# A change to a kernel

A Trainium2 kernel in raw Bass. Each change is traced through the code before it is run; then its result is given, and at the end why.

## The inputs

From the reference program:

~~~python
D_MODEL = 2048
BATCH = 1
SEQ = 256
DEPTH = 2
CHUNK = 64
Q_BLOCK = 128
MLA_HEADS = 8
MLA_Q_RANK = 512
MLA_KV_RANK = 512
MLA_NOPE = 128
MLA_ROPE = 64
MLA_V = 128
ROPE_THETA = 10000.0
GLA_HEADS = 4
GLA_DK = 128
GLA_DV = 256
GLA_GATE_RANK = 16
GLA_GATE_NORM = 16.0
SGU_BLOCK = 128
SGU_DFF = 2 * D_MODEL
SGU_HALF = SGU_DFF // 2
SGU_GROUPS = 16
SGU_GROUP_DIM = SGU_HALF // SGU_GROUPS
N_EXPERTS = 16
N_GROUPS = 4
EXPERTS_PER_GROUP = N_EXPERTS // N_GROUPS
GROUP_SCORE_K = 2
TOP_K = 2
D_EXPERT = 512
ALPHA = (2.0 * DEPTH) ** 0.25
BETA = (8.0 * DEPTH) ** -0.25
EPS = 1e-6
N_EVEN = (DEPTH + 1) // 2
N_ODD = DEPTH // 2
EVEN_WIDTHS = (MLA_Q_RANK, MLA_KV_RANK, MLA_ROPE,
               GLA_HEADS * GLA_DK, GLA_HEADS * GLA_DK, GLA_HEADS * GLA_DV,
               GLA_GATE_RANK, GLA_HEADS * GLA_DV)
EVEN_SPLITS = tuple(int(c) for c in np.cumsum(EVEN_WIDTHS)[:-1])
EVEN_IN = int(sum(EVEN_WIDTHS))
MIX_WIDTH = MLA_HEADS * MLA_V + GLA_HEADS * GLA_DV
~~~

The reference program's inputs, by name, type and shape:

~~~text
x: float32 [1, 256, 2048]
positions: int32 [1, 256]
ev_w_in: float32 [1, 2048, 4176]
ev_q_norm: float32 [1, 512]
ev_kv_norm: float32 [1, 512]
ev_w_uq: float32 [1, 512, 8, 192]
ev_w_ukv: float32 [1, 512, 8, 256]
ev_w_gk2: float32 [1, 16, 512]
ev_b_gk2: float32 [1, 512]
ev_gla_norm: float32 [1, 256]
ev_w_out: float32 [1, 2048, 2048]
od_w_in: float32 [1, 2048, 4096]
od_sgu_ln_g: float32 [1, 2048]
od_sgu_ln_b: float32 [1, 2048]
od_w_s: float32 [1, 16, 128, 128]
od_b_s: float32 [1, 16, 128]
od_w_out: float32 [1, 2048, 2048]
ln_mix_g: float32 [2, 2048]
ln_mix_b: float32 [2, 2048]
ln_ffn_g: float32 [2, 2048]
ln_ffn_b: float32 [2, 2048]
router_w: float32 [2048, 16]
router_b: float32 [16]
moe_w_gate: float32 [2, 16, 2048, 512]
moe_w_up: float32 [2, 16, 2048, 512]
moe_w_down: float32 [2, 16, 512, 2048]
~~~

## The kernel

This version passes the check below. Parts that the changes do not touch are left out, as marked.

~~~python
from contextlib import ExitStack
import numpy as np
import concourse.bass as bass
from concourse import mybir
ALU = mybir.AluOpType
ACT = mybir.ActivationFunctionType
AX_X = mybir.AxisListType.X
F32 = mybir.dt.float32
F32R = mybir.dt.float32r
I32 = mybir.dt.int32
P = 128
D = 2048
SEQ = 256
TT = SEQ // P
KT = D // P
NB = 512
NBLK = D // NB
DEPTH = 2
CHUNK = 64
HEADS, NOPE, ROPE, VD = 8, 128, 64, 128
HALF = ROPE // 2
RANK = 512
GH, GDK, GDV, GRANK = 4, 128, 256, 16
W_IN = 4096
CQ, CKV, GQ, GK, GV, GO = 0, 512, 1024, 1536, 2048, 3072
TAIL = ROPE + GRANK
GROUPS = 16
NEXP, NGRP, EPG, DEXP = 16, 4, 4, 512
CAP = 64
NQUAD = NEXP // 4
ROUNDS = SEQ // CAP
# ... lines 32 to 52 left out
N_ATT_BLOCKS = 2
PER_QUAD = 12 * 4
T_IN0, T_OUT0, T_IN1, T_OUT1 = range(0, 32, 8)
def is_wide(layer, q, e):
    return layer == 1 and isinstance(q, int) and 4 * q + e == WIDE
def fills(Q):
    return 8 * Q + (8 if isinstance(Q, int) and Q > NQUAD + WIDE_Q else 0)
def outs(Q):
    return 4 * Q + (4 if isinstance(Q, int) and Q > NQUAD + WIDE_Q else 0)
def ring():
    seen, group, before = [0, 0, 0], [], []
    for sb in range(SB_END):
        if sb < SB_OUT0:
            g = sb % 2
        elif SB_MOE0 <= sb < SB_IN1:
            g = (sb - SB_MOE0) % 3
        elif sb >= SB_MOE1:
            g = (sb - SB_MOE1) % 3
        else:
            g = (sb - SB_OUT0) % 2 if sb < SB_MOE0 else (sb - SB_IN1) % 2
        if sb == SB_OUT0:
            seen[0] += N_ATT_BLOCKS
        group.append(g)
        before.append(seen[g])
        seen[g] += 1
    return group, before
GROUP, LANDED = ring()
def landed_before(sb, j):
    moe = sum(SB_MOE0 <= k < SB_IN1 and GROUP[k] == GROUP[sb] for k in range(sb))
# ... lines 82 to 87 stand in the diff
def dense(sb):
    return sb if sb < SB_MOE0 else sb - 3 * NEXP
POOL_BLOCK = SB_IN1
def low_count(sb, j):
    return 4 * (dense(sb) - (1 if sb > POOL_BLOCK else 0)) + j + 1
OVER_PE = ([("xg", q) for q in range(8)] + ["slots"] + [("gu", j) for j in range(4)] + ["turned"]
           + [(w, p) for p in range(2) for w in ("down", "sum")])
OVER_ACT = [("xg", q) for q in range(8)] + ["slots", "gu_out", "silu"] + [("y", p) for p in range(2)]
OVER_DVE = ["ranked", "placed", "weight", "product"] + [(w, p) for p in range(2) for w in ("y", "sum")]
CONST = {}
_at = 0
for _n, _w in [("ident", P), ("lower", P), ("ones", P), ("suffix", P), ("chunk_of", 2), ("iota0", P),
               ("inv_freq", HALF), ("fold", NEXP), ("before", EPG * EPG), ("sixteen", NEXP), ("quarters", 2 * MORE), ("number", NEXP), ("late", NEXP)]:
    CONST[_n] = (_at, _at + _w)
    _at += _w
CW = _at
def constants():
    c = np.zeros((P, CW), np.float32)
    i = np.arange(P)
    def put(name, value):
        a, b = CONST[name]
        c[:, a:b] = value
    put("ident", np.eye(P))
    put("lower", i[:, None] < i[None, :])
    put("ones", 1.0)
    same = (i[:, None] // CHUNK) == (i[None, :] // CHUNK)
    put("suffix", ((i[:, None] > i[None, :]) & same) / 16.0)
    put("chunk_of", ((i[:, None] // CHUNK) == np.arange(2)[None, :]) / 16.0)
    put("iota0", i[None, :])
    put("inv_freq", (np.float32(1) / (10000.0 ** (np.arange(0, ROPE, 2) / ROPE)).astype(np.float32))[None, :])
    put("fold", (i % 32)[:, None] == np.arange(NEXP)[None, :])
    k = np.arange(EPG)
    put("before", np.where(k[None, :] < k[:, None], 0.0, TINY).reshape(1, -1))
    put("quarters", ((i % 64)[:, None] == np.arange(2 * MORE)[None, :]))
    put("number", np.arange(NEXP)[None, :])
    put("late", (np.arange(NEXP) >= 4)[None, :])
    put("sixteen", (NEXP - np.arange(NEXP))[None, :])
    return c
FILLS = (
    [("gqT", t, "a") for t in range(TT)]
    + [("cqT", t, "v") for t in range(TT)] + [("ckvT", t, "v") for t in range(TT)]
    + [("krT", 0, "a")]
    + [("z", t, "v") for t in range(TT)]
    + [("qr", t, "v") for t in range(TT)]
    + [("qn", i, "a") for i in range(4)]
# ... lines 133 to 139 stand in the diff
    + [("pT", i, "a") for i in range(6)]
    + [("o", i, "v") for i in range(4)]
)
def bank_of(k):
    return (k + 2) % 8
FILL_AT = {(n, i): k for k, (n, i, _) in enumerate(FILLS)}
EMPTIED = {}
for _who in "av":
    for _k, (_n, _i, _w) in enumerate([f for f in FILLS if f[2] == _who]):
        EMPTIED[(_n, _i)] = (_who, _k + 1)
def build(nc, A, out):
    with ExitStack() as ctx:
        def sem(name):
            return ctx.enter_context(nc.semaphore(name))
        at = [0]
        def sb(name, shape, dt=F32, offset=None):
            size = 4 * int(np.prod(shape[1:]))
            if offset is None:
                offset = at[0]
                at[0] += (size + 31) // 32 * 32
            return nc.alloc_sbuf_tensor_at(name, shape, dt, offset=base + offset)
        base = (nc.sbuf_base + 63) // 64 * 64
        w_land = sb("w_land", [P, 8, 4 * NB])
        w_lo = sb("w_lo", [P, 8, 4 * NB], F32R, offset=0)
        split_at = at[0] // 2
        w_hi = sb("w_hi", [P, 4, 4 * NB], F32R)
        w_all = sb("w_all", [P, 12, 4 * NB], offset=0)
        X = sb("X", [P, TT, D])
        t_at = at[0]
        T_hi = sb("T_hi", [P, KT * SEQ], F32R)
        T_lo = sb("T_lo", [P, KT * SEQ], F32R)
        rows_at = at[0]
        rows = sb("rows", [P, NBLK, 2, NB])
        x0T = sb("x0T", [P, KT, SEQ], offset=rows_at)
# ... lines 174 to 177 left out
        gnorm = sb("gnorm", [P, GDV])
# ... lines 179 to 188 left out
        def cst(name, n=P):
            a, b = CONST[name]
            return const[0:n, a:b]
        ident = cst("ident")
        H = sb("H", [P, TT, W_IN], offset=b_at)
        r_at = b_at + TT * W_IN * 4
        cosT = sb("cosT", [P, TT, HALF], offset=r_at)
        sinT = sb("sinT", [P, TT, HALF], offset=r_at + 256)
        ropet = sb("ropet", [P, 4, TT, HALF], offset=r_at + 512)
        posi = sb("posi", [P, TT], I32, offset=r_at + 1536)
        posf = sb("posf", [P, TT], offset=r_at + 1568)
        kr_rot = sb("kr_rot", [P, TT, ROPE], offset=r_at + 2624)
        st_at = r_at + 3136
        att = sb("att", [P, 96], offset=st_at)
        tailT = sb("tailT", [TAIL, SEQ], offset=st_at + 384)
        squares = sb("squares", [P, 2, RANK], offset=st_at + 384 + 4 * SEQ)
        o = [split_at]
        def over(name, shape, where=o):
            t = sb(name, shape, offset=where[0])
            where[0] += 4 * int(np.prod(shape[1:]))
            return t
        sc_at = o[0]
        S0 = over("S0", [P, HEADS, P])
        S1 = over("S1", [P, HEADS, SEQ])
        pT0 = over("pT0", [P, HEADS, P])
        pT1 = over("pT1", [P, HEADS, TT, P])
        states = sb("states", [P, GH, 4, GDV], offset=sc_at)
        qrr = over("qrr", [P, TT, HEADS, ROPE])
# ... lines 217 to 223 stand in the diff
        cqT = over("cqT", [P, 4, SEQ], o2)
        ckvT = over("ckvT", [P, 4, SEQ], o2)
        gqT = over("gqT", [P, GH, SEQ], o2)
# ... lines 227 to 233 stand in the diff
        assert o2[0] <= t_at + 2 * 4 * KT * SEQ
        o3 = [b_at]
        def moe_buf(name, shape, dt=F32):
            t = sb(name, shape, dt, offset=o3[0])
            o3[0] += (4 * int(np.prod(shape[1:])) + 31) // 32 * 32
            return t
        xg = sb("xg", [P, KT, 4 * CAP], offset=rows_at)
        gu_s = moe_buf("gu_s", [P, DEXP])
        gu_x = moe_buf("gu_x", [P, DEXP])
        gsil = moe_buf("gsil", [P, 4, ALL])
        hT_even, hT_odd = moe_buf("hT_even", [P, 4, ALL]), moe_buf("hT_odd", [P, 4, CAP])
        hT = (hT_even, hT_odd)
        xg_x = moe_buf("xg_x", [P, KT, MORE])
        y_hi = moe_buf("y_hi", [P, 2, NB], F32R)
        y_lo = moe_buf("y_lo", [P, 2, NB], F32R)
        rt = moe_buf("rt", [P, 2, 4, SEQ])
        early = sb("early", [P, 2, 4 * NB], offset=o3[0] - 4 * 2 * 4 * NB)
        place_r = moe_buf("place_r", [P, TT, 4, 2, CAP], F32R)
        placeT = moe_buf("placeT", [P, 2, SEQ], F32R)
        ident_r = moe_buf("ident_r", [P, P], F32R)
        route = moe_buf("route", [P, 16, TT, NEXP])
        rank = moe_buf("rank", [P, TT, NEXP])
        comb = moe_buf("comb", [P, TT, NEXP])
        rank_o = moe_buf("rank_o", [P, TT, NEXP])
        comb_o = moe_buf("comb_o", [P, TT, NEXP])
        number_of = moe_buf("number_of", [P, NEXP], I32)
        hot = moe_buf("hot", [P, 4, NEXP])
        cur = moe_buf("cur", [P, TT, 4])
        weight = moe_buf("weight", [P, 4, TT])
        logitsT = moe_buf("logitsT", [P, SEQ])
        o4 = [b_at]
        UV = over("UV", [P, TT, 2 * D], o4)
        U, V = UV[:, :, 0:D], UV[:, :, D:2 * D]
        ws = over("ws", [P, GROUPS, P], o4)
        bs = over("bs", [GROUPS, P], o4)
        bsT = over("bsT", [P, GROUPS], o4)
        end = max(st_at + 384 + 4 * SEQ + 8 * RANK, o3[0], o4[0])
        assert base + end <= nc.sbuf_usable_end, (base + end, nc.sbuf_usable_end)
# ... lines 272 to 276 left out
        bank = [ctx.enter_context(nc.psum_tensor(f"bank{i}", [P, NB], F32)) for i in range(8)]
# ... lines 278 to 287 left out
        att_filled, att_out_a, att_out_v = sem("att_filled"), sem("att_out_a"), sem("att_out_v")
# ... lines 289 to 313 left out
        over_landed, over_pe, over_act, over_dve = ([sem(f"over{layer}_{n}") for layer in range(DEPTH)]
# ... lines 315 to 390 left out
        def _(sp):
# ... lines 392 to 422 left out
            sp.wait_ge(att_out_v, EMPTIED[("o", 3)][1])
# ... lines 424 to 495 left out
        def _(pool):
            def load_rows(g, b, n):
                if n:
                    pool.wait_ge(rows_used, n)
                for i, v in enumerate((g, b)):
# ... lines 501 to 517 left out
            for dst, src in ((rw[:], A["router_w"]),
# ... lines 519 to 523 left out
                pool.dma_start(dst, src, allow_slow_non_contiguous=True).then_inc(const_in, 16)
# ... lines 525 to 528 left out
            for dst, src in ((rw[:], A["router_w"]), (gb[:], A["mix_gb"][1])):
                pool.dma_start(dst, src).then_inc(const_in, 16)
# ... lines 531 to 538 left out
        def _(pe):
            def three(dst, hi_l, lo_l, hi_r, lo_r, start, stop):
                pe.matmul(dst, hi_l, hi_r, start=start, stop=False)
                pe.matmul(dst, hi_l, lo_r, start=False, stop=False)
                return pe.matmul(dst, lo_l, hi_r, start=False, stop=stop)
            def transposes(t0, q, src, ready):
                for a in range(TT):
# ... lines 546 to 549 left out
                    for c in range(4):
                        ins = pe.transpose(bank[4 + (g + 2) % 4][:, c * P:(c + 1) * P], src(a, 4 * q + c), ident)
# ... lines 552 to 577 left out
            for j in range(4):
                pe.wait_ge(t_low, 2 * j + 2)
                wait_low(pe, 0, j)
                for c in range(4):
                    t = 4 * j + c
                    ins = three(bank[0][0:TAIL, 0:SEQ], hi(j, TAIL)[:, c, :], lo(j, 0, TAIL)[:, c, :], xT_hi[:, t, :],
# ... lines 584 to 588 left out
            for a in range(TT):
                ins = pe.transpose(bank[7][:, a * ROPE:(a + 1) * ROPE], tailT[0:ROPE, a * P:(a + 1) * P],
                                   const[0:ROPE, 0:ROPE])
# ... lines 592 to 598 left out
            pe.wait_ge(gemm_out_v, IN0_FULL - 1)
            gemm_block(IN0_FULL, 0)
            pe.wait_ge(gemm_out_a, IN0_FULL)
            pe.wait_ge(gemm_out_v, IN0_FULL)
            def begin(name, i=0):
                k = FILL_AT[(name, i)]
                if k >= 8:
                    emptied(*FILLS[k - 8][:2])
                return bank[bank_of(k)]
            def emptied(name, i=0):
                who, n = EMPTIED[(name, i)]
                pe.wait_ge(att_out_a if who == "a" else att_out_v, n)
            def end(ins):
                ins.then_inc(att_filled, 1)
            for a in range(TT):
                b = begin("gqT", a)
                for h in range(GH):
                    ins = pe.transpose(b[:, h * P:(h + 1) * P], H[:, a, GQ + h * GDK:GQ + (h + 1) * GDK], ident)
                end(ins)
            for w, (name, c0) in enumerate((("cqT", CQ), ("ckvT", CKV))):
                for a in range(TT):
                    b = begin(name, a)
                    if (w, a) == (1, 1):
                        pe.wait_ge(kr_rotated, 1)
                    pe.wait_ge(c_normed, 2 * w + a + 1)
                    for t in range(4):
                        ins = pe.transpose(b[:, t * P:(t + 1) * P], H[:, a, c0 + t * P:c0 + (t + 1) * P], ident)
                    end(ins)
            b = begin("krT")
# ... lines 628 to 634 stand in the diff
            pe.wait_ge(lr_ready, 1)
            for a in range(TT):
                b = begin("z", a)
                ins = pe.matmul(b[:], lrT[0:GRANK + 1, a * P:(a + 1) * P], w_land[0:GRANK + 1, 0, 0:NB],
                                start=True, stop=True)
                end(ins)
            emptied("cqT", 1)
            pe.wait_ge(landed[0][1], 16 * 6)
            for a in range(TT):
                b = begin("qr", a)
                for c in range(4):
                    ins = pe.matmul(b[:], cqT[:, c, a * P:(a + 1) * P], land(1)[:, c, :], start=c == 0, stop=c == 3)
                end(ins)
            def per_head(name, i, slot, rhs):
                b = begin(name, i)
                for k in range(2):
                    h = (2 * i + k) % 4
                    for c in range(4):
                        ins = pe.matmul(b[:, k * SEQ:(k + 1) * SEQ], land(slot)[:, c, h * P:(h + 1) * P], rhs[:, c, :],
                                        start=c == 0, stop=c == 3)
                end(ins)
            for i in range(4):
                if i % 2 == 0:
                    pe.wait_ge(landed[0][2 + i // 2], 16 * 6)
                per_head("qn", i, 2 + i // 2, cqT)
            for a in range(TT):
                b = begin("suf", a)
                pe.wait_ge(logg_ready, a + 1)
                end(pe.matmul(b[:], cst("suffix"), lg[:, a, :], start=True, stop=True))
            b = begin("dec")
            for a in range(TT):
                for h in range(GH):
                    ins = pe.matmul(b[:, 2 * (TT * h + a):2 * (TT * h + a) + 2], lg[:, a, h * GDK:(h + 1) * GDK],
# ... lines 668 to 692 stand in the diff
            for i in range(4):
                a, q = i // 2, i % 2
                b = begin("ob", i)
                for k in range(2):
                    h = 2 * q + k
                    for cc in range(2):
                        s = slice(a * P + cc * CHUNK, a * P + (cc + 1) * CHUNK)
                        ins = pe.matmul(b[cc * CHUNK:(cc + 1) * CHUNK, k * GDV:(k + 1) * GDV], gqT[:, h, s],
# ... lines 701 to 719 stand in the diff
                    pe.wait_ge(landed[0][2 + half], 16 * 7)
                b = begin("v", i)
                for c in range(4):
                    ins = pe.matmul(b[:], ckvT[:, c, a * P:(a + 1) * P], land(2 + half)[:, c, :],
                                    start=c == 0, stop=c == 3)
                end(ins)
            for i in range(6):
                b = begin("pT", i)
                pe.wait_ge(p_ready, 1 if i < 2 else 2)
                for k in range(4):
                    if i < 2:
                        src = S0[:, 4 * i + k, :]
                    else:
                        m = 4 * (i - 2) + k
                        src = S1[:, m // 2, (m % 2) * P:(m % 2 + 1) * P]
                    ins = pe.transpose(b[:, k * P:(k + 1) * P], src, ident)
                end(ins)
            emptied("pT", 5)
            emptied("v", 3)
            for i in range(4):
                a, q = i // 2, i % 2
                b = begin("o", i)
                for k in range(4):
                    h = 4 * q + k
                    for kb in range(a + 1):
                        pt = pT0[:, h, :] if a == 0 else pT1[:, h, kb, :]
                        ins = pe.matmul(b[:, k * P:(k + 1) * P], pt, vv[:, kb, h * VD:(h + 1) * VD],
                                        start=kb == 0, stop=kb == a)
                end(ins)
            def router_tokens(layer, q, a):
# ... lines 750 to 754 left out
                for c in range(4):
                    t = 4 * q + c
                    ins = pe.transpose(bank[4 + a][:, c * P:(c + 1) * P], X[:, a, t * P:(t + 1) * P], ident)
                ins.then_inc(r_filled, 1)
            def logits(layer, q):
# ... lines 760 to 762 left out
                for c in range(4):
                    t = 4 * q + c
                    ins = pe.matmul(bank[7][RC * c:RC * c + RC, 0:SEQ], rw[:, t, :], rt[:, q % 2, c, :],
# ... lines 766 to 783 left out
            out_projection(0, SB_OUT0, IN0_FULL + 1, T_OUT0,
                           lambda a, t: H[:, a, (GV, 0)[t // 8] + t % 8 * P:(GV, 0)[t // 8] + t % 8 * P + P],
                           lambda q, a: emptied("o", 3 if q >= 2 else 0))
            def route_tokens(layer):
# ... lines 788 to 799 left out
                for a in range(TT):
                    dst = bank[0][:, 64 + 32 * a:64 + 32 * a + NEXP]
                    if a:
                        pe.matmul(dst, cst("ones"), sel[:, 0, :], start=True, stop=False)
                    ins = pe.matmul(dst, cst("lower"), sel[:, a, :], start=a == 0, stop=True)
# ... lines 805 to 808 left out
            def gather(Q, n, qs=range(8), down_rows=None):
                for q in qs:
# ... lines 811 to 816 left out
                    for c in range(2):
                        t = 2 * q + c
                        dst = bank[1 + q % 3][:, c * 4 * CAP:c * 4 * CAP + n * CAP].rearrange("p (e s) -> p e s", e=n)
                        for k in range(2):
                            for a in range(TT):
                                ins = pe.matmul(dst, (x_hi, x_lo)[k][:, a, t * P:(t + 1) * P], place_r[:, a, 0:n, 0, :],
# ... lines 823 to 836 left out
            halves = [slice(0, CAP), slice(CAP, 2 * CAP)]
            def experts(layer):
# ... lines 839 to 841 left out
                def body(q, first, last):
                    Q = NQUAD * layer + q
                    def two_units(pos, dst, cols, start, stop, again=False):
                        pe.wait_ge(*U.landed(q, pos))
                        for c in range(4):
                            for h in range(2):
                                ins = pe.matmul(dst[halves[h], :], cols(c), U.weights(q, pos + h)[:, c, :],
# ... lines 849 to 879 left out
                    def scatter(e, p, final=None):
# ... lines 881 to 885 left out
                        for a in range(TT):
# ... lines 887 to 890 left out
                            for k in range(2):
                                for h in range(2):
                                    rows_h, at_h = (slice(0, ALL), h) if wide else (halves[h], p)
# ... lines 894 to 979 left out
            def overflow(layer):
                P_, A_, V_ = over_pe[layer], over_act[layer], over_dve[layer]
                for r in range(1, ROUNDS):
                    with pe.Fori(0, NEXP) as e:
# ... lines 984 to 1004 left out
                        def two_units(i, dst, cols, first, last):
                            pe.wait_ge(over_landed[layer], 16 * 6 * e + (16 * 6 * NEXP * (r - 1) + 16 * i + 16))
                            for c in range(4):
                                for h in range(2):
                                    w = w_all[:, h, :].rearrange("p (c n) -> p c n", c=4)
                                    ins = pe.matmul(dst[halves[h], :], cols(c), w[:, c, :], start=first and c == 0,
# ... lines 1011 to 1045 left out
            for i in range(4):
                for k in range(4):
                    ins = pe.transpose(bank[4 + i][:, k * P:(k + 1) * P], ws[:, 4 * i + k, :], ident)
# ... lines 1049 to 1075 left out
        def _(act):
            chain = Chain(act, chain_a)
            def split(sb, n=NB, js=range(4), h=None, count=None):
                for j in js:
# ... lines 1080 to 1085 left out
                    act.copy(w_hi[:, j, 0:4 * n], w_land[:, 4 * h + j, 0:4 * n]).then_inc(hi_done, 1)
            def transposed(t0, g):
                q, a = g // 2, g % 2
                act.wait_ge(t_filled, t0 - T_OUT0 + g + 1)
                act.copy(xT_hi[:, 4 * q:4 * q + 4, a * P:(a + 1) * P],
# ... lines 1091 to 1112 left out
            def router_tokens(layer, q):
                for a in range(TT):
                    act.wait_ge(r_filled, 8 * layer + 2 * q + a + 1)
                    act.copy(rt[:, q % 2, :, a * P:(a + 1) * P], bank[4 + a][:].rearrange("p (c s) -> p c s", c=4)) \
                        .then_inc(r_out, 1)
            def out_blocks(layer, sb0):
                split(sb0 + 1)
                for b in range(1, NBLK):
# ... lines 1121 to 1123 left out
                    if b == 1:
                        act.copy(ident_r[:], ident).then_inc(ident_ready, 1)
                    if b + 1 < NBLK:
                        split(sb0 + b + 1, js=[2, 3])
            for j in range(4):
                act.wait_ge(xT_in[j], 16)
                act.copy(xT_hi[:, 4 * j:4 * j + 4, :], x0T[:, 4 * j:4 * j + 4, :]).then_inc(t_high, 2)
                split(0, n=TAIL, js=[j])
            def in0_out(b, half):
                act.wait_ge(used, 4 * b + 4)
                act.copy(H[:, 0, bass.ds((b - 1) * NB, NB)], bank[2 * half][:]).then_inc(gemm_out_a, 1)
            split(1)
            act.wait_ge(used, 4)
            act.copy(tailT[:], bank[0][0:TAIL, 0:SEQ]).then_inc(gemm_out_a, 1)
            with act.Fori(0, IN0_FULL // 2 - 1) as i:
                for p in range(2):
                    split(2 * i + (p + 2), h=p, count=i + 1)
                    in0_out(2 * i + (p + 1), (p + 1) % 2)
            act.wait_ge(gemm_out_v, 3)
            for w in range(2):
                for a in range(TT):
                    ge(act, rms_sq, 2 * w + a - 1)
                    act.activation(squares[:, a, :], H[:, a, w * RANK:(w + 1) * RANK], ACT.Square,
                                   accum_out=att[:, 2 * w + a:2 * w + a + 1]).then_inc(rms_sq, 1)
            act.wait_ge(ident_in, 16)
            act.wait_ge(trig_ready, 1)
            act.activation(sinT[:], ropet[:, 0], ACT.Sin).then_inc(trig_done, 1)
            act.activation(cosT[:], ropet[:, 1], ACT.Sin).then_inc(trig_done, 1)
            split(IN0_FULL)
            in0_out(IN0_FULL - 1, 1)
            act.wait_ge(rms_rec, 1)
            act.activation(att[:, 8:12], att[:, 4:8], ACT.Sqrt).then_inc(rms_root, 1)
            in0_out(IN0_FULL, 0)
            def filled(name, i=0):
                act.wait_ge(att_filled, FILL_AT[(name, i)] + 1)
                return bank[bank_of(FILL_AT[(name, i)])]
            def out_(ins):
                ins.then_inc(att_out_a, 1)
            for a in range(TT):
                b = filled("gqT", a)
                out_(act.mul(gqT[:, :, a * P:(a + 1) * P], b[:].rearrange("p (h s) -> p h s", h=GH), GDK ** -0.5))
# ... lines 1165 to 1171 stand in the diff
                chain.wait()
                chain(act.activation(la[:, a, :], la[:, a, :], ACT.Exp, scale=-1.0))
                chain.wait()
                act.activation(la[:, a, :], la[:, a, :], ACT.Ln, bias=1.0).then_inc(z_soft, 1)
            for i in range(4):
                b = filled("qn", i)
                out_(act.copy(qnT[:, 2 * i:2 * i + 2, :], b[:].rearrange("p (h s) -> p h s", h=2)))
            for a in range(TT):
                b = filled("suf", a)
                out_(act.activation(la[:, a, :], b[:], ACT.Exp))
            b = filled("dec")
            out_(act.activation(dec[:].rearrange("p h c -> p (h c)"), b[:, 0:GH * 4], ACT.Exp))
# ... lines 1184 to 1194 stand in the diff
            for i in range(4):
                b = filled("ob", i)
                a, q = i // 2, i % 2
                for k in range(2):
                    m = GH * a + 2 * q + k
                    ge(act, ob_sq, m - 1)
                    act.activation(lg[:, 0, (m % 2) * GDV:(m % 2 + 1) * GDV], b[:, k * GDV:(k + 1) * GDV], ACT.Square,
                                   accum_out=att[:, 16 + m:17 + m]).then_inc(ob_sq, 1)
                if q:
                    act.wait_ge(ob_rec, a + 1)
                    act.activation(att[:, 32 + GH * a:32 + GH * (a + 1)], att[:, 24 + GH * a:24 + GH * (a + 1)],
# ... lines 1206 to 1215 stand in the diff
                act.activation(S[:], S[:], ACT.Exp).then_inc(p_ready, 1)
                for i in (2 * a, 2 * a + 1):
                    b = filled("v", i)
                    half, ta = i // 2, i % 2
                    out_(act.copy(vv[:, ta, half * NB:(half + 1) * NB], b[:]))
            for i in range(6):
                b = filled("pT", i)
                if i < 2:
                    dst = pT0[:, 4 * i:4 * i + 4, :]
                else:
                    dst = pT1[:, 2 * (i - 2):2 * (i - 2) + 2, :, :].rearrange("p h k s -> p (h k) s")
                out_(act.copy(dst, b[:].rearrange("p (h s) -> p h s", h=4)))
            split(SB_OUT0, js=[0])
            first_block(SB_OUT0, T_OUT0, done=1)
            out_blocks(0, SB_OUT0)
            def tokens_out(Q, wide=False, qs=(0, 2, 4, 6)):
                for t in range(0, KT if wide else 0, 2):
                    act.wait_ge(xg_fill, fills(Q) + t + 1)
                    act.copy(xg[:, t, :].rearrange("p (e s) -> p e s", e=4),
                             bank[1 + t % 3][:].rearrange("p (e k s) -> p e k s", e=4, k=2)[:, :, 0, :])
                    act.copy(xg_x[:, t, :], bank[1 + t % 3][:, CAP:ALL]).then_inc(xg_out_a, 1)
                for q in () if wide else qs:
                    act.wait_ge(xg_fill, fills(Q) + q + 1)
                    act.copy(xg[:, 2 * q:2 * q + 2, :], bank[1 + q % 3][:].rearrange("p (c s) -> p c s", c=2)) \
                        .then_inc(xg_out_a, 1)
            def experts(layer):
                U = Units(layer)
                def body(q, first, last):
                    Q = NQUAD * layer + q
                    def up_gate(pos, e):
                        act.wait_ge(used, U.used(q, pos + 7))
                        ge(act, turned, 4 * Q + e)
                        if is_wide(layer, q, e):
                            act.copy(gu_x[:], bank[1][:])
                        act.copy(gu_s[:], bank[0][:]).then_inc(gu_out, 1)
# ... lines 1251 to 1260 left out
                    def slots(e):
# ... lines 1262 to 1264 left out
                        act.copy(placeT[:, e % 2, :], bank[1][:, 0:SEQ]).then_inc(slots_out, 1)
                    def y_out(pos, e, p):
                        act.wait_ge(used, U.used(q, pos + 2 * p + 1))
                        ge(act, scat_fill, 8 * (4 * Q + e) + (0 if is_wide(layer, q, e - 1) else 4 * p - 4))
                        act.copy(y_hi[:, p, :], bank[2 + p][:]).then_inc(y_hi_done, 1)
                    def down_wide(pos, e, following):
                        for p in range(2):
                            act.wait_ge(used, U.used(q, pos + 2 * p + 1))
                            act.wait_ge(scat_fill, 8 * (4 * Q + e) + 4 * p)
                            for h in range(2):
                                ins = act.copy(y_hi[0:ALL, h, :], bank[2 + h][0:ALL, :])
# ... lines 1276 to 1301 left out
            def overflow(layer):
                P_, A_ = over_pe[layer], over_act[layer]
                for r in range(1, ROUNDS):
                    with act.Fori(0, NEXP) as e:
                        def after(s, steps, name):
                            act.wait_ge(s, len(steps) * e + (len(steps) * NEXP * (r - 1) + steps.index(name) + 1))
                        for q in range(8):
                            after(P_, OVER_PE, ("xg", q))
                            act.copy(xg[:, 2 * q:2 * q + 2, 0:CAP],
                                     bank[1][:, 0:2 * CAP].rearrange("p (c s) -> p c s", c=2)).then_inc(A_, 1)
                        after(P_, OVER_PE, "slots")
                        act.copy(placeT[:, 0, :], bank[1][:, 0:SEQ]).then_inc(A_, 1)
                        after(P_, OVER_PE, ("gu", 3))
                        act.copy(gu_s[:], bank[0][:]).then_inc(A_, 1)
# ... lines 1316 to 1318 left out
                        for p in range(2):
                            after(P_, OVER_PE, ("down", p))
                            act.copy(y_hi[:, p, :], bank[2][:]).then_inc(A_, 1)
            def moe(layer):
                sb0 = (SB_MOE0, SB_MOE1)[layer]
                def high(n):
                    for a in range(TT):
                        act.wait_ge(x_ready, 16 * layer + 2 * n + a + 1)
                        act.copy(x_hi[:, a, n * NB:(n + 1) * NB], X[:, a, n * NB:(n + 1) * NB]).then_inc(x_high, 1)
# ... lines 1328 to 1334 left out
                act.copy(logitsT[:, :], bank[7][:, 0:SEQ]).then_inc(logits_out, 1)
# ... lines 1336 to 1360 left out
            def in1_out(b, half, dst, n):
                act.wait_ge(used, 4 * (SB_IN1 + b) + 4)
                for a in range(TT):
                    act.activation(dst[:, a, bass.ds(n * NB, NB)], bank[2 * half + a][:], ACT.Gelu_apprx_tanh) \
# ... lines 1365 to 1369 left out
            for i in range(4):
                act.wait_ge(sgu_filled, i + 1)
                act.copy(ws[:, 4 * i:4 * i + 4, :], bank[4 + i][:].rearrange("p (g s) -> p g s", g=4)) \
                    .then_inc(wsT_copied, 1)
            for b in range(2, NBLK):
                split(SB_IN1 + b + 1)
                in1_out(b, b % 2, V, b)
                if b == 2:
                    act.wait_ge(sgu_filled, 5)
                    act.copy(bsT[:], bank[4][:, 0:GROUPS]).then_inc(wsT_copied, 1)
# ... lines 1380 to 1389 left out
        def _(dve):
            chain = Chain(dve, chain_v)
            def split(sb, n=NB, js=range(4), h=None):
                if h is None:
                    h, sb = GROUP[sb], dense(sb)
                for j in js:
                    dve.wait_ge(hi_done, 4 * sb + j + 1)
                    w = slice(0, 4 * n)
                    dve.tensor_tensor(w_lo[:, 4 * h + j, w], w_land[:, 4 * h + j, w], w_hi[:, j, w], ALU.subtract) \
                        .then_inc(lo_done_v, 1)
            def transposed(t0, g):
                q, a = g // 2, g % 2
                dve.wait_ge(t_high, t0 + g + 1)
                v = (slice(None), slice(4 * q, 4 * q + 4), slice(a * P, (a + 1) * P))
# ... lines 1404 to 1427 left out
            def gained(k, x, signal, ms, after=lambda m: None):
                for i, m in enumerate([*ms, None]):
# ... lines 1430 to 1445 left out
            for j in range(4):
                dve.wait_ge(t_high, 2 * j + 2)
                v = (slice(None), slice(4 * j, 4 * j + 4))
                dve.tensor_tensor(xT_lo[v], x0T[v], xT_hi[v], ALU.subtract).then_inc(t_low, 2)
                split(0, n=TAIL, js=[j])
            def in0_out(b, half):
                dve.wait_ge(used, 4 * b + 4)
                dve.tensor_copy(H[:, 1, bass.ds((b - 1) * NB, NB)], bank[2 * half + 1][:]).then_inc(gemm_out_v, 1)
# ... lines 1454 to 1471 left out
            for i, part in enumerate((C2PI_A, C2PI_B, C2PI_C)):
# ... lines 1473 to 1494 left out
            for w in range(2):
                for a in range(TT):
                    v = H[:, a, w * RANK:(w + 1) * RANK]
# ... lines 1498 to 1501 left out
            k_raw = bank[7][:, 0:TT * ROPE].rearrange("p (a d) -> p a d", a=TT)
            k1, k2 = k_raw[:, :, 0:HALF], k_raw[:, :, HALF:ROPE]
# ... lines 1504 to 1508 left out
            chain(dve.tensor_tensor(kr_rot[:, :, 0:HALF], ropet[:, 0], ropet[:, 1], ALU.subtract))
            dve.tensor_tensor(kr_rot[:, :, HALF:ROPE], ropet[:, 2], ropet[:, 3], ALU.add).then_inc(kr_rotated, 1)
# ... lines 1511 to 1514 left out
            def filled(name, i=0):
                dve.wait_ge(att_filled, FILL_AT[(name, i)] + 1)
                return bank[bank_of(FILL_AT[(name, i)])]
            def out_(ins):
                ins.then_inc(att_out_v, 1)
            def heads_of(x, n):
                return x.unsqueeze(1).to_broadcast([P, n, x.shape[1]])
            for w, (name, dst) in enumerate((("cqT", cqT), ("ckvT", ckvT))):
                for a in range(TT):
                    b = filled(name, a)
                    out_(dve.tensor_tensor(dst[:, :, a * P:(a + 1) * P], b[:].rearrange("p (c s) -> p c s", c=4),
                                           gains[:, w, :].unsqueeze(2).to_broadcast([P, 4, P]), ALU.mult))
            for a in range(TT):
                b = filled("z", a)
                dve.wait_ge(z_soft, a + 1)
                out_(dve.scalar_tensor_tensor(lg[:, a, :], b[:], 0.0, la[:, a, :], ALU.min, ALU.subtract))
                dve.wait_ge(att_out_v, EMPTIED[("z", a)][1])
                dve.sem_inc(logg_ready, 1)
            for a in range(TT):
                b = filled("qr", a)[:].rearrange("p (h d) -> p h d", h=HEADS)
                q1, q2 = b[:, :, 0:HALF], b[:, :, HALF:ROPE]
                cos, sin = heads_of(cosT[:, a, :], HEADS), heads_of(sinT[:, a, :], HEADS)
                chain(dve.tensor_tensor(rtmp[:, 0], q1, cos, ALU.mult))
                chain(dve.tensor_tensor(rtmp[:, 1], q2, sin, ALU.mult))
                chain.wait()
                chain(dve.tensor_tensor(qrr[:, a, :, 0:HALF], rtmp[:, 0], rtmp[:, 1], ALU.subtract))
                chain.wait()
                chain(dve.tensor_tensor(rtmp[:, 0], q2, cos, ALU.mult))
                out_(dve.tensor_tensor(rtmp[:, 1], q1, sin, ALU.mult))
                chain.wait()
                dve.wait_ge(att_out_v, EMPTIED[("qr", a)][1])
                dve.tensor_tensor(qrr[:, a, :, HALF:ROPE], rtmp[:, 0], rtmp[:, 1], ALU.add).then_inc(qr_rotated, 1)
                dve.wait_ge(qr_rotated, a + 1)
            for a in range(TT):
                dve.wait_ge(att_out_a, EMPTIED[("suf", a)][1])
                dve.tensor_tensor(kdec[:, a, :], H[:, a, GK:GK + GH * GDK], la[:, a, :], ALU.mult) \
                    .then_inc(kdec_ready, 1)
            dve.wait_ge(att_out_a, EMPTIED[("dec", 0)][1])
# ... lines 1553 to 1564 stand in the diff
                    (out_ if k else chain)(ins)
            for a in range(TT):
                dve.wait_ge(go_silu, a + 1)
                v = H[:, a, GO:W_IN].rearrange("p (h d) -> p h d", h=GH)
                chain(dve.tensor_tensor(v, v, heads_of(gnorm[:], GH), ALU.mult))
            for a in range(TT):
                dve.wait_ge(ob_sq, GH * (a + 1))
                m = att[:, 24 + GH * a:24 + GH * (a + 1)]
                chain(dve.tensor_scalar(m, att[:, 16 + GH * a:16 + GH * (a + 1)], 1.0 / GDV, EPS, ALU.mult, ALU.add))
                chain.wait()
                dve.reciprocal(m, m).then_inc(ob_rec, 1)
                dve.wait_ge(ob_root, a + 1)
                for q in range(2):
                    b = filled("ob", 2 * a + q)
                    for k in range(2):
                        h = 2 * q + k
                        ins = dve.scalar_tensor_tensor(
                            H[:, a, GV + h * GDV:GV + (h + 1) * GDV], b[:, k * GDV:(k + 1) * GDV],
                            att[:, 32 + GH * a + h:33 + GH * a + h], H[:, a, GO + h * GDV:GO + (h + 1) * GDV],
                            ALU.mult, ALU.mult)
                        (out_ if k else chain)(ins)
            for a, S in enumerate((S0, S1)):
                keys = P * (a + 1)
                dve.wait_ge(att_out_a, EMPTIED[("s", (1, 5)[a])][1])
                chain(dve.memset(S[0:CHUNK, :, keys - CHUNK:keys], -BIG))
                chain.wait()
                mx = att[:, 40 + HEADS * a:40 + HEADS * (a + 1)]
                chain(dve.tensor_reduce(mx, S[:], AX_X, ALU.max))
                chain.wait()
                dve.tensor_tensor(S[:], S[:], mx.unsqueeze(2).to_broadcast([P, HEADS, keys]), ALU.subtract) \
                    .then_inc(s_shifted, 1)
            for a, S in enumerate((S0, S1)):
                dve.wait_ge(p_ready, a + 1)
                chain(dve.tensor_reduce(att[:, 56 + HEADS * a:56 + HEADS * (a + 1)], S[:], AX_X, ALU.add))
# ... lines 1599 to 1601 left out
            for i in range(4):
# ... lines 1603 to 1605 left out
                b = filled("o", i)
                r = att[:, 72 + HEADS * a + 4 * q:72 + HEADS * a + 4 * q + 4]
                out_(dve.tensor_tensor(H[:, a, q * NB:(q + 1) * NB].rearrange("p (h d) -> p h d", h=4),
# ... lines 1609 to 1632 left out
            def low(layer, n):
                for a in range(TT):
                    v = slice(n * NB, (n + 1) * NB)
# ... lines 1636 to 1653 left out
                    step(dve.tensor_tensor(d, d, cst("before").rearrange("p (i j) -> p i j", i=EPG).unsqueeze(1)
                                           .to_broadcast([P, n, EPG, EPG]), ALU.is_ge))
# ... lines 1656 to 1922 left out
            dve.memset(ws[CHUNK:P, :, 0:CHUNK], 0.0).then_inc(wsT_ready, 1)
# ... lines 1924 to 1957 left out
def laid_out(inputs):
    x = {n: np.asarray(inputs[n]) for n in _INS}
    x["xT"] = x["x"][0].reshape(SEQ, KT, P).transpose(2, 1, 0)
    w = x["ev_w_in"][0]
    kr, lr = slice(2 * RANK, 2 * RANK + ROPE), slice(w.shape[1] - GH * GDV - GRANK, w.shape[1] - GH * GDV)
# ... lines 1963 to 1966 left out
    q = x.pop("ev_w_uq")[0].reshape(4, P, HEADS, NOPE + ROPE).transpose(1, 0, 2, 3)
    kv = x.pop("ev_w_ukv")[0].reshape(4, P, HEADS, NOPE + VD).transpose(1, 0, 2, 3)
# ... lines 1969 to 1979 left out
def kernel(**inputs):
# ... lines 1981 to 1988 left out
    out = nc.dram_tensor("out_x", (1, SEQ, D), F32, kind="ExternalOutput").ap()
# ... lines 1990 to 1992 left out
~~~

## The check

Each version is built for the chip and then run in the instruction-level simulator with its race detector on. The run must end, and the outputs must be finite and agree with the reference within bounds. A version can fail by a data race, a semaphore race, a deadlock, NaN or inf, wrong values, a read of memory that it has not written, or a refusal by the build. The simulator fills memory that was never written with NaN and refuses most reads of bytes that still belong to an earlier tile.

## Change 1, to the kernel above

~~~diff
--- before.py
+++ after.py
@@ -82,6 +82,10 @@
     return LANDED[sb] - (moe if j % 2 else 0)
 def sum_bank(a, h, final=None):
     return 4 + 2 * a + h if final is None else ((0, 1, 4, 5), (6, 7, 0, 1))[final][2 * a + h]
+def state_of(i, k):
+    return 2 * (i // 4) + i % 2, 2 * (i % 4 // 2) + k
+def heads_in(i):
+    return [2 * n + i % 2 for n in (range(4) if i < 2 else range(2 * ((i - 2) // 2), 2 * ((i - 2) // 2) + 2))]
 def freed_by(sb):
     return max(k for k in range(sb) if GROUP[k] == GROUP[sb]
                or GROUP[sb] == 2 and not (SB_MOE0 <= k < SB_IN1 or k >= SB_MOE1))
@@ -133,7 +137,7 @@
     + [("suf", t, "a") for t in range(TT)] + [("dec", 0, "a")]
     + [("upd", i, "v") for i in range(8)]
     + [("kn", i, "a") for i in range(4)]
-    + [("qrT", i, "a") for i in range(4)]
+    + [("qrT", i, "a") for i in range(TT)]
     + [("ob", i, "v") for i in range(4)]
     + [("s", i, "a") for i in range(6)]
     + [("v", i, "a") for i in range(4)]
@@ -217,7 +221,7 @@
         o[0] = 2 * split_at
         qnT = over("qnT", [P, HEADS, SEQ])
         knT = over("knT", [P, HEADS, SEQ])
-        qrT = over("qrT", [ROPE, HEADS, SEQ])
+        qrT = over("qrT", [P, HEADS // 2, SEQ])
         vv = over("vv", [P, TT, HEADS * VD])
         assert o[0] <= t_at - 4 * TT * D
         o2 = [t_at]
@@ -227,7 +231,7 @@
         lg = over("lg", [P, TT, GH * GDK], o2)
         kdec = over("kdec", [P, TT, GH * GDK], o2)
         la = over("la", [P, TT, GH * GDK], o2)
-        krT = over("krT", [ROPE, SEQ], o2)
+        krT = over("krT", [P, SEQ], o2)
         lrT = over("lrT", [32, SEQ], o2)
         dec = over("dec", [P, GH, 4], o2)
         rtmp = over("rtmp", [P, 2, HEADS, HALF], o2)
@@ -628,7 +632,8 @@
             pe.wait_ge(gemm_out_a, IN0_FULL + 1)
             pe.wait_ge(gemm_out_v, IN0_FULL + 1)
             for a in range(TT):
-                ins = pe.transpose(b[0:ROPE, a * P:(a + 1) * P], kr_rot[:, a, :], ident)
+                for r in (slice(0, ROPE), slice(ROPE, P)):
+                    ins = pe.matmul(b[r, a * P:(a + 1) * P], kr_rot[:, a, :], ident, start=True, stop=True)
             end(ins)
             pe.wait_ge(landed[0][0], 16 * 6)
             pe.wait_ge(bias_in, 16)
@@ -668,25 +673,27 @@
                                     cst("chunk_of"), start=True, stop=True)
             end(ins)
             pe.wait_ge(kdec_ready, TT)
-            for i in range(8):
-                b = begin("upd", i)
+            for i in range(0, 8, 2):
+                banks = [begin("upd", i + cc) for cc in range(2)]
                 for k in range(2):
-                    c, h = (2 * i + k) // GH, (2 * i + k) % GH
-                    r = slice(CHUNK * (c % 2), CHUNK * (c % 2) + CHUNK)
-                    ins = pe.matmul(b[:, k * GDV:(k + 1) * GDV], kdec[r, c // 2, h * GDK:(h + 1) * GDK],
-                                    H[r, c // 2, GV + h * GDV:GV + (h + 1) * GDV], start=True, stop=True)
-                end(ins)
+                    for cc in range(2):
+                        c, h = state_of(i + cc, k)
+                        r = slice(CHUNK * cc, CHUNK * cc + CHUNK)
+                        ins = pe.matmul(banks[cc][:, k * GDV:(k + 1) * GDV], kdec[r, c // 2, h * GDK:(h + 1) * GDK],
+                                        H[r, c // 2, GV + h * GDV:GV + (h + 1) * GDV], start=True, stop=True)
+                        if k:
+                            end(ins)
             emptied("ckvT", 1)
             for i in range(4):
                 if i % 2 == 0:
                     pe.wait_ge(landed[0][i // 2], 16 * 7)
                 per_head("kn", i, i // 2, ckvT)
-            for i in range(4):
-                a, q = i // 2, i % 2
-                b = begin("qrT", i)
+            for a in range(TT):
+                b = begin("qrT", a)
                 pe.wait_ge(qr_rotated, a + 1)
                 for k in range(4):
-                    ins = pe.transpose(b[0:ROPE, k * P:(k + 1) * P], qrr[:, a, 4 * q + k, :], ident)
+                    ins = pe.transpose(b[:, k * P:(k + 1) * P],
+                                       qrr[:, a, 2 * k:2 * k + 2, :].rearrange("p h d -> p (h d)"), ident)
                 end(ins)
             emptied("upd", 7)
             emptied("gqT", 1)
@@ -701,19 +708,20 @@
                                         states[:, h, 2 * a + cc, :], start=True, stop=True)
                 end(ins)
             emptied("kn", 3)
-            emptied("qrT", 3)
-            for i in range(6):
+            emptied("qrT", 1)
+            for i in range(0, 6, 2):
                 a = 0 if i < 2 else 1
                 keys = P * (a + 1)
-                per = NB // keys
-                h0 = i * 4 if a == 0 else (i - 2) * 2
-                b = begin("s", i)
-                for k in range(per):
-                    h = h0 + k
-                    dst = b[:, k * keys:(k + 1) * keys]
-                    pe.matmul(dst, qnT[:, h, a * P:(a + 1) * P], knT[:, h, 0:keys], start=True, stop=False)
-                    ins = pe.matmul(dst, qrT[:, h, a * P:(a + 1) * P], krT[:, 0:keys], start=False, stop=True)
-                end(ins)
+                banks = [begin("s", i + odd) for odd in range(2)]
+                for k, h in enumerate(heads_in(i)):
+                    for odd in range(2):
+                        pe.matmul(banks[odd][:, k * keys:(k + 1) * keys], qnT[:, h + odd, a * P:(a + 1) * P],
+                                  knT[:, h + odd, 0:keys], start=True, stop=False)
+                    for odd, r in enumerate((slice(0, ROPE), slice(ROPE, P))):
+                        ins = pe.matmul(banks[odd][:, k * keys:(k + 1) * keys], qrT[r, h // 2, a * P:(a + 1) * P],
+                                        krT[r, 0:keys], start=False, stop=True)
+                        if k == NB // keys - 1:
+                            end(ins)
             for i in range(4):
                 half, a = i // 2, i % 2
                 if a == 0:
@@ -1165,7 +1173,7 @@
             act.wait_ge(ones_set, 1)
             act.copy(lrT[0:GRANK, :], tailT[ROPE:TAIL, :]).then_inc(lr_ready, 1)
             b = filled("krT")
-            out_(act.copy(krT[:, :], b[0:ROPE, 0:SEQ]))
+            out_(act.copy(krT[:, :], b[:, 0:SEQ]))
             for a in range(TT):
                 b = filled("z", a)
                 chain(act.activation(la[:, a, :], b[:], ACT.Abs))
@@ -1184,11 +1192,9 @@
             for i in range(4):
                 b = filled("kn", i)
                 out_(act.copy(knT[:, 2 * i:2 * i + 2, :], b[:].rearrange("p (h s) -> p h s", h=2)))
-            for i in range(4):
-                b = filled("qrT", i)
-                a, q = i // 2, i % 2
-                out_(act.copy(qrT[:, 4 * q:4 * q + 4, a * P:(a + 1) * P],
-                              b[0:ROPE, :].rearrange("p (h s) -> p h s", h=4)))
+            for a in range(TT):
+                b = filled("qrT", a)
+                out_(act.copy(qrT[:, :, a * P:(a + 1) * P], b[:].rearrange("p (h s) -> p h s", h=4)))
             for a in range(TT):
                 v = H[:, a, GO:W_IN]
                 act.activation(v, v, ACT.Silu).then_inc(go_silu, 1)
@@ -1206,10 +1212,11 @@
                                    ACT.Sqrt).then_inc(ob_root, 1)
             for i in range(6):
                 b = filled("s", i)
+                h0 = heads_in(i)[0]
                 if i < 2:
-                    dst = S0[:, 4 * i:4 * i + 4, :]
+                    dst = S0[:, h0:HEADS:2, :]
                 else:
-                    dst = S1[:, 2 * (i - 2):2 * (i - 2) + 2, :]
+                    dst = S1[:, h0:h0 + 3:2, :]
                 out_(act.mul(dst, b[:].rearrange("p (h s) -> p h s", h=dst.shape[1]), (NOPE + ROPE) ** -0.5))
             for a, S in enumerate((S0, S1)):
                 act.wait_ge(s_shifted, a + 1)
@@ -1553,12 +1560,12 @@
             for i in range(8):
                 b = filled("upd", i)
                 for k in range(2):
-                    c, h = (2 * i + k) // GH, (2 * i + k) % GH
+                    c, h = state_of(i, k)
                     upd = b[:, k * GDV:(k + 1) * GDV]
                     if c == 0:
                         ins = dve.tensor_copy(states[:, h, 0, :], upd)
                     else:
-                        dve.wait_ge(att_out_v, EMPTIED[("upd", i - 2)][1])
+                        dve.wait_ge(att_out_v, EMPTIED[("upd", i - (1 if c % 2 else 3))][1])
                         dve.wait_ge(chain_v, chain.n)
                         ins = dve.scalar_tensor_tensor(states[:, h, c, :], states[:, h, c - 1, :],
                                                        dec[:, h, c:c + 1], upd, ALU.mult, ALU.add)
~~~

### Trace

1. Hunks, in order.
 - New helpers `state_of(i, k)` and `heads_in(i)`.
 - `FILLS`: "qrT" goes from 4 entries to `TT` = 2, so every later fill index and PSUM bank moves by two.
 - `qrT` becomes `[P, 4, SEQ]`; `krT` becomes `[P, SEQ]`.
 - PE: krT is made by two identity matmuls into partition halves; upd and s work on bank pairs; qrT packs two heads per transpose.
 - ACT: copies of krT, qrT and s follow the new layouts.
 - DVE: upd uses `state_of` and a new wait index.

2. Fill numbers now: gqT 0-1, cqT 2-3, ckvT 4-5, krT 6, z 7-8, qr 9-10, qn 11-14, suf 15-16, dec 17, upd 18-25, kn 26-29, qrT 30-31, ob 32-35, s 36-41, v 42-45, pT 46-51, o 52-55. By `(k + 2) % 8`, pT sits in banks 0,1,2,3,4,5 and o in 6,7,0,1. Before the change pT was 48-53 (banks 2 to 7) and o was 54-57 (banks 0 to 3). `EMPTIED` is computed from the same list, so the counts move with it. The code after the attention still has to match the new banks; step 9 takes that up.

3. krT: `pe.matmul(b[r, ...], kr_rot[:, a, :], ident, ...)` is lhsT [128,64] against [128,128], giving kr transposed at partitions 0-63 and again at 64-127. Could the second start erase the first? The Trainium skill's PSUM page makes the zero region a bank by written quadrants and clears bits only; the halves are different quadrants and nothing accumulates. All 128 partitions are written before ACT copies `b[:, 0:SEQ]`. Closed.

4. upd: `state_of(0,0)` = (0,0), (1,0) = (1,0), (2,0) = (0,2), (3,1) = (1,3), (4,0) = (2,0), (7,1) = (3,3). All 16 (chunk, head) pairs occur once. Row tile 0-63 always writes `banks[0]` and 64-127 `banks[1]`, so two row tiles do not share a bank. The `end` calls come at k = 1, in the order i, i+1, matching 18, 19. Does the DVE wait name the producer? c = 1 at i = 1 needs i = 0 (i-1); c = 2 at i = 4 needs head 0 of chunk 1, which is i = 1 (i-3); i = 6 needs 3; i = 7 needs 6. `chain_v` covers the k = 0 instructions. Right.

5. Begin waits for pairs: fill 19 needs 11 (qn 0) emptied, 25 needs 17 (dec), all earlier fills that ACT or DVE drain without the current pair. For s, fill 37 needs 29 (kn 3), 39 needs 31 (qrT 1), 41 needs 33 (ob 1). No cycle.

6. qrT: `qrr[:, a, 2 * k:2 * k + 2, :]` is [128,128]; the transpose puts head 2k on partitions 0-63 and 2k+1 on 64-127. ACT copies four blocks to `qrT[:, :, a*P:(a+1)*P]`. A reader of head h+odd takes `qrT[r, h // 2]` with r by odd, and `krT[r]` has a copy in both halves; start partitions agree at 0 and 64. Right values.

7. s: `heads_in(0)` = 0,2,4,6; `heads_in(2)` = 0,2; `heads_in(4)` = 4,6. Bank odd gets h+1, and ACT's `heads_in(i)[0]` with `S0[:, h0:HEADS:2, :]` or `S1[:, h0:h0 + 3:2, :]` selects 4 or 2 heads. Does a start clear an open group? In each bank the sequence is nope k (start), rope k (stop), then nope k+1; the next start comes after the add. The concurrent half-row matmuls write different banks. Closed.

8. Space: `qrT` takes 4096 bytes instead of 8192, so `vv` starts 4096 bytes lower, at 20480 from the start of the w_hi region, reaching 28672. `w_hi[:, 0]` covers bytes 0-8191, so the printed `split(SB_OUT0, js=[0])` touches only qnT, last read by s. Its j = 2 slice, 16384-24575, now holds part of vv; old j = 3 held vv. The remaining splits lie in `first_block`, left out, so this stays undecided. krT grows in partitions, not in bytes.

9. After the attention. Out-projection transposes write `bank[4 + (g + 2) % 4]`; ACT's `q, a = g // 2, g % 2` gives g = 2q + a. So g = 0 goes to bank 6, g = 1 to 7, g = 2 to 4, g = 3 to 5. Their readiness condition for layer 0 is `lambda q, a: emptied("o", 3 if q >= 2 else 0)`, so q = 0 and 1 wait only for o 0. Formerly banks 6 and 7 held pT 4 and 5, and `emptied("pT", 5)` had closed them. Now bank 6 holds o 0 and bank 7 holds o 1.

10. Is g = 1 ordered after DVE's read of o 1? PE issues o 0 to o 3, with begin waits on fills 44-47 (v 2, v 3, pT 0, pT 1), none of them an o read. It then waits for `att_out_v` at o 0's count. That count closes bank 6 for g = 0. For g = 1 the same count is met already, while `dve.tensor_tensor(H[:, a, q * NB:...` for i = 1 may still be reading bank 7; its increment is one higher. PE's own program order says nothing about DVE. Could ACT's draining of g = 0 order it? ACT waits on `t_filled` and does not wait for o 1 in the printed lines. Lines 546-549 are left out; the readiness call is their printed condition, and a reuse wait at g = 1 would concern an earlier transpose, not o 1.

11. Consequence: PE's write of bank 7 and DVE's read of bank 7 are unordered, in the same quadrants. The PSUM page says two engines on one bank and quadrant at once raise a collision, and the chip does not arbitrate. Banks 4 and 5 held pT 4 and 5, emptied, so g = 2, 3 are safe; for q >= 2 the o 3 count covers banks 6 and 7.

12. Forecast: the pair arithmetic, the packing and the new waits hold. The shortened fill list moves o 1 into bank 7, where the first out-projection transposes write under a wait for o 0 only. An unordered PE write against a DVE read is expected to be reported first; a hidden wait in lines 546-549 or in `out_projection` is what could save it.

Verdict before the run: it fails with a data race (chance of passing: 21 in 100).

### Result

The version failed with a data race.

~~~text
PsumBankConflict: PSUM bank conflict (core 0): PE WRITE(bank7) and the earlier DVE READ(bank7) both use PSUM bank 7, partitions 0-31, and nothing orders them: the earlier instruction is DVE instruction #142 and engine PE is only synchronized with DVE instructions through #140.
Prior Instruction I-11158 : DVE TensorTensor wait:S[att_filled]>=54 out=[dt.float32@H_68_set+512:[[8192, 128], [1, 512]]] in=[dt.float32@bank7_set:[[512, 128], [1, 512]], dt.float32@att_75_set+76:[[96, 128], [1, 4], [0, 128]]] op=AluOpType.mult  update:S[att_out_v]++1
Current Instruction I-2602 :  PE Matmult wait:S[att_out_v]>=21 out=[dt.float32@bank7_set:[[512, 128], [1, 128]]] in=[dt.float32@const_58_set:[[818, 128], [1, 128]], dt.float32@H_68_set+6144:[[8192, 128], [1, 128]]] start_tensor_calc=True stop_tensor_calc=True is_transpose=True tile_size=(128, 128) tile_position=(0, 0) 
~~~

## Trying a fix

Step 10 found it. DVE #142 is the read of o 1 (`att_filled` >= 54) in bank 7; the transpose waits for `att_out_v` >= 21, o 0. Counts 22 to 24 close o 1 to o 3; waiting for 24 also empties banks 0 and 1.

~~~diff
--- before.py
+++ after.py
@@ -792,5 +792,5 @@
             out_projection(0, SB_OUT0, IN0_FULL + 1, T_OUT0,
                            lambda a, t: H[:, a, (GV, 0)[t // 8] + t % 8 * P:(GV, 0)[t // 8] + t % 8 * P + P],
-                           lambda q, a: emptied("o", 3 if q >= 2 else 0))
+                           lambda q, a: emptied("o", 3))
             def route_tokens(layer):
                 router_sums(range(0, KT // 2))
~~~

Every layer 0 transpose now follows all four DVE reads of the attention outputs, so banks 6, 7, 0 and 1 are free. The printed DVE drains of o need only fills that PE issued earlier, so no cycle is seen. Left-out lines could still hide a wait among those drains, or let the moved `vv` meet a split of `w_hi`; both look less likely than a pass. Chance of passing: 80 in 100.

The patched version passed the check.

The run confirms that waiting for o 3 orders the early out-projection transposes after the read of o 1; the patched version was not run on a chip. It cures the fault with more order than bank 7 needs: `3 if q >= 2 else a` would name the reader of each of banks 6 and 7, but it was not tried. The overlap of the transposes for q = 0 and 1 with the later o drains is given up. The hunks of the change all stay.

## Why change 1 failed

The rule that decides is on the Trainium skill's PSUM page: two engines on one bank and quadrant need an order. A semaphore wait gives that order only for work that comes before the increments it counts. In the passing kernel pT 4 and 5 held banks 6 and 7, and `emptied("pT", 5)` closed both before any o fill. By that page an overlap on a chip raises a collision and can spoil the read, so a chip is exposed too; not run.

The trace in hindsight. The forecast was right, and by the real cause. Steps 9 and 10 decided it. Step 10 rested in part on the left-out lines of the transposes; the message shows that no wait there ordered the pair. Step 8 left open whether the lower `vv` meets a later split of `w_hi`. The patched version keeps that `qrT` shape and so that placement, and it passed in the simulator. The pair order of upd and s, the packed qrT rows and the doubled krT stand in the patched version too.

To carry over. When a change adds, removes or moves an entry in a list whose index picks PSUM banks, recompute the bank of every entry whose index changed, and check that the code after the list, which reuses fixed banks, is still ordered after the reads of the fills that now hold them.
